# A change to a kernel

A Trainium2 kernel in Tile. Each change is traced through the code before it is run; then its result is given, and at the end why.

## The reference

~~~python
import math
import jax, jax.numpy as jnp
from jax import lax
import numpy as np
D_MODEL = 2048
BATCH = 1
SEQ = 512
DEPTH = 1
DEC_BATCH = 1
DEC_SEQ = 64
PAST_LEN = 512
CHUNK = 64
N_HEADS = 8
HEAD_DIM = 128
ATTN_W = N_HEADS * HEAD_DIM
CONV_GROUPS = 8
CONV_CH = D_MODEL - ATTN_W
CONV_WIDTH = 3
IN_COLS = 3 * ATTN_W + 3 * CONV_CH
D_FF = ((8 * D_MODEL + 3 * 256 - 1) // (3 * 256)) * 256
QBLOCK = 128
EPS = 1e-6
kernel_name = "stick_breaking_shortconv_hybrid_stream_step"
def rmsnorm(x, g):
    xf = x.astype(jnp.float32)
    y = xf * lax.rsqrt(jnp.mean(xf * xf, axis=-1, keepdims=True) + EPS) * g.astype(jnp.float32)
    return y.astype(x.dtype)
def stick_breaking(q, k, v, q_pos, k_pos):
    z = jnp.einsum('bqhd,bkhd->bhqk', q.astype(jnp.float32), k.astype(jnp.float32)) / math.sqrt(HEAD_DIM)
    mask = (k_pos[None, :] < q_pos[:, None])[None, None]
    log_1mb = jnp.where(mask, jax.nn.log_sigmoid(-z), 0.0)
    after = lax.cumsum(log_1mb, axis=3, reverse=True) - log_1mb
    w = jnp.where(mask, jnp.exp(jax.nn.log_sigmoid(z) + after), 0.0)
    return jnp.einsum('bhqk,bkhd->bqhd', w.astype(v.dtype), v)
def stick_breaking_blocks(q, k, v, q_offset):
    B, T, H, Dh = q.shape
    k_pos = jnp.arange(k.shape[1])
    if T <= QBLOCK:
        return stick_breaking(q, k, v, q_offset + jnp.arange(T), k_pos)
    nb = T // QBLOCK
    qb = q.reshape(B, nb, QBLOCK, H, Dh).transpose(1, 0, 2, 3, 4)
    starts = q_offset + jnp.arange(nb) * QBLOCK
    out = lax.map(lambda a: stick_breaking(a[0], k, v, a[1] + jnp.arange(QBLOCK), k_pos), (qb, starts))
    return out.transpose(1, 0, 2, 3, 4).reshape(B, T, H, Dh)
def hybrid_layer(x, k_past, v_past, conv_past, g_norm1, w_in, g_q, g_k, conv_w,
                 g_attn_out, g_conv_out, w_out, g_norm2, w_gate, w_up, w_down):
    B, T, _ = x.shape
    P = k_past.shape[1]
    hn = rmsnorm(x, g_norm1)
    proj = hn @ w_in
    q, k, v, gb, gc, hc = jnp.split(proj, [ATTN_W, 2 * ATTN_W, 3 * ATTN_W,
                                           3 * ATTN_W + CONV_CH, 3 * ATTN_W + 2 * CONV_CH], axis=-1)
    q = rmsnorm(q.reshape(B, T, N_HEADS, HEAD_DIM), g_q)
    k = rmsnorm(k.reshape(B, T, N_HEADS, HEAD_DIM), g_k)
    v = v.reshape(B, T, N_HEADS, HEAD_DIM)
    k_all = jnp.concatenate([k_past.astype(k.dtype), k], axis=1)
    v_all = jnp.concatenate([v_past.astype(v.dtype), v], axis=1)
    o_attn = stick_breaking_blocks(q, k_all, v_all, P).reshape(B, T, ATTN_W)
    u = gc * hc
    padded = jnp.concatenate([conv_past.astype(u.dtype), u], axis=1)
    conv = (conv_w[0] * padded[:, 0:T] + conv_w[1] * padded[:, 1:T + 1]
            + conv_w[2] * padded[:, 2:T + 2])
    o_conv = gb * conv
    new_conv = padded[:, -(CONV_WIDTH - 1):]
    mix = jnp.concatenate([rmsnorm(o_attn, g_attn_out), rmsnorm(o_conv, g_conv_out)], axis=-1)
    x = x + mix @ w_out
    h2 = rmsnorm(x, g_norm2)
    x = x + (jax.nn.silu(h2 @ w_gate) * (h2 @ w_up)) @ w_down
    return x, k, v, new_conv
def setup_inputs(seed: int = 0) -> dict:
    key = jax.random.key(seed)
    ks = jax.random.split(key, 20)
    f32 = jnp.float32
    nrm = lambda k, shape, s: jax.random.normal(k, shape, f32) * s
    return {
        "x_prompt": nrm(ks[0], (BATCH, SEQ, D_MODEL), 1.0),
        "x_sample": nrm(ks[1], (DEC_BATCH, DEC_SEQ, D_MODEL), 1.0),
        "cache_k": nrm(ks[2], (DEPTH, DEC_BATCH, PAST_LEN, N_HEADS, HEAD_DIM), 1.0),
        "cache_v": nrm(ks[3], (DEPTH, DEC_BATCH, PAST_LEN, N_HEADS, HEAD_DIM), 1.0),
        "state_conv": nrm(ks[4], (DEPTH, DEC_BATCH, CONV_WIDTH - 1, CONV_CH), 1.0),
        "g_norm1": 1.0 + nrm(ks[5], (DEPTH, D_MODEL), 0.01),
        "w_in": nrm(ks[6], (DEPTH, D_MODEL, IN_COLS), D_MODEL ** -0.5),
        "g_q": 1.0 + nrm(ks[7], (DEPTH, HEAD_DIM), 0.01),
        "g_k": 1.0 + nrm(ks[8], (DEPTH, HEAD_DIM), 0.01),
        "conv_w": nrm(ks[9], (DEPTH, CONV_WIDTH, CONV_CH), CONV_WIDTH ** -0.5),
        "g_attn_out": 1.0 + nrm(ks[10], (DEPTH, ATTN_W), 0.01),
        "g_conv_out": 1.0 + nrm(ks[11], (DEPTH, CONV_CH), 0.01),
        "w_out": nrm(ks[12], (DEPTH, D_MODEL, D_MODEL), D_MODEL ** -0.5),
        "g_norm2": 1.0 + nrm(ks[13], (DEPTH, D_MODEL), 0.01),
        "w_gate": nrm(ks[14], (DEPTH, D_MODEL, D_FF), D_MODEL ** -0.5),
        "w_up": nrm(ks[15], (DEPTH, D_MODEL, D_FF), D_MODEL ** -0.5),
        "w_down": nrm(ks[16], (DEPTH, D_FF, D_MODEL), D_FF ** -0.5),
    }
def reference(x_prompt, x_sample, cache_k, cache_v, state_conv, g_norm1, w_in, g_q, g_k,
              conv_w, g_attn_out, g_conv_out, w_out, g_norm2, w_gate, w_up, w_down):
    yp, ys = x_prompt, x_sample
    kp_l, vp_l, cp_l, ks_l, vs_l, cs_l = [], [], [], [], [], []
    for l in range(DEPTH):
        wts = (g_norm1[l], w_in[l], g_q[l], g_k[l], conv_w[l], g_attn_out[l], g_conv_out[l],
               w_out[l], g_norm2[l], w_gate[l], w_up[l], w_down[l])
        kp0 = jnp.zeros((yp.shape[0], 0, N_HEADS, HEAD_DIM), yp.dtype)
        cp0 = jnp.zeros((yp.shape[0], CONV_WIDTH - 1, CONV_CH), yp.dtype)
        yp, kp, vp, cp = hybrid_layer(yp, kp0, kp0, cp0, *wts)
        ys, kn, vn, cn = hybrid_layer(ys, cache_k[l], cache_v[l], state_conv[l], *wts)
        kp_l.append(kp); vp_l.append(vp); cp_l.append(cp)
        ks_l.append(kn); vs_l.append(vn); cs_l.append(cn)
    k_prompt = jnp.stack(kp_l); v_prompt = jnp.stack(vp_l); conv_prompt = jnp.stack(cp_l)
    k_sample = jnp.stack(ks_l); v_sample = jnp.stack(vs_l); conv_sample = jnp.stack(cs_l)
    return (yp, ys, k_prompt, v_prompt, conv_prompt, k_sample, v_sample, conv_sample)
_drawn_inputs = setup_inputs
def setup_inputs(seed=0):
    import zlib
    import numpy as np
    out = dict(_drawn_inputs(seed))
    spreads = {}
    factors = {'g_norm1': 3.739,
     'g_q': 8.0,
     'g_k': 5.404,
     'g_attn_out': 47.129,
     'g_conv_out': 43.536,
     'g_norm2': 31.593,
     'state_conv': 3.977}
    for name, (base, spread) in spreads.items():
        noise = np.random.default_rng([zlib.crc32(name.encode()), seed]).standard_normal(out[name].shape)
        drawn = base * np.exp(spread * noise) if base else spread * noise
        out[name] = __import__('jax').numpy.asarray(drawn.astype(out[name].dtype))
    for name, factor in factors.items():
        out[name] = (out[name] * factor).astype(out[name].dtype)
    return out
~~~

## The kernel

This version passes the check below. Parts that the changes do not touch are left out, as marked.

~~~python
import heapq
import math
from contextlib import ExitStack
import concourse.bass as bass
import concourse.tile as tile
from concourse import mybir
from concourse.masks import make_identity
from concourse._compat import with_exitstack
F32 = mybir.dt.float32
F32R = mybir.dt.float32r
AF = mybir.ActivationFunctionType
ALU = mybir.AluOpType
PSUM = bass.MemoryType.PSUM
P = 128
TP = 512
TS = 64
T = TP + TS
HALF = T // 2
HALVES = ((0, HALF), (HALF, T))
D = 2048
KD = D // P
# ... lines 22 to 26 left out
NFF = FF // P
# ... lines 28 to 31 left out
NP = KD // 2
NFP = NFF // 2
# ... lines 34 to 48 left out
NA = len(HEADS_A)
def down_calls():
# ... lines 51 to 56 left out
    assert gone == NFP
    return calls
class Pipeline:
    def __init__(self):
        self.now, self.seq, self.heap = 0, 0, []
    def spawn(self, gen, delay=0):
        self.seq += 1
        heapq.heappush(self.heap, (self.now + delay, self.seq, gen))
    def run_due(self):
        while self.heap and self.heap[0][0] <= self.now:
            gen = heapq.heappop(self.heap)[2]
            try:
                self.spawn(gen, next(gen))
            except StopIteration:
                pass
    def tick(self):
        self.now += 1
        self.run_due()
    def flush(self):
        while self.heap:
            self.now = max(self.now, self.heap[0][0])
            self.run_due()
@with_exitstack
def tile_hybrid_stream_step(
# ... lines 81 to 83 left out
    g_attn_out, g_conv_out, w_out, g_norm2, w_gate, w_up, w_down,
    y_prompt, y_sample, k_prompt, v_prompt, conv_prompt, k_sample, v_sample, conv_sample,
):
    nc = tc.nc
    mm = nc.tensor.matmul
    xp, xs = x_prompt[0], x_sample[0]
    ck, cv = cache_k[0, 0], cache_v[0, 0]
    w_in, w_out, w_gate, w_up, w_down = w_in[0], w_out[0], w_gate[0], w_up[0], w_down[0]
# ... lines 92 to 95 left out
    const = ctx.enter_context(tc.tile_pool(name="const", bufs=1, side="left"))
    wpool = ctx.enter_context(tc.tile_pool(name="wpool", bufs=2, side="left"))
    rpool = ctx.enter_context(tc.tile_pool(name="rpool", bufs=1, side="left"))
    tmp = tc.alloc_tile_pool(name="tmpa", bufs=2, side="left")
    rpad = ctx.enter_context(tc.tile_pool(name="rpad", bufs=1, side="right"))
    rpad.tile([P, 56], F32, name="rpad_t")
    ypool = tc.alloc_tile_pool(name="ypool", bufs=1, reuse_waits="tile", side="right")
    tpool = tc.alloc_tile_pool(name="tpool", bufs=1, reuse_waits="tile", side="right")
    xpool = tc.alloc_tile_pool(name="xpool", bufs=1, side="right")
    lpool = tc.alloc_tile_pool(name="lpool", bufs=1, reuse_waits="tile", side="left")
    xt_dram = tc.dram_tile([KD, P, T], F32, name="xt_dram")
    x2_dram = tc.dram_tile([KD, P, T], F32, name="x2_dram")
    hid_dram = tc.dram_tile([NFP, 2 * FORMS, P, HALF], F32, name="hid_dram")
    qk_dram = tc.dram_tile([NH, 2, P, T], F32, name="qk_dram")
    v_dram = tc.dram_tile([NH, P, 5, P], F32, name="v_dram")
    mixc_dram = tc.dram_tile([NG, P, 2, T], F32, name="mixc_dram")
    ps_pj = ctx.enter_context(tc.tile_pool(name="ps_pj", bufs=3, space=PSUM))
    ps_z = tc.alloc_tile_pool(name="ps_z", bufs=1, space=PSUM)
    def misc(name):
        return ps_z.tile([P, 512], F32, tag="misc", name=name, bufs=2)
    specs = []
    for half in (1, 0):
# ... lines 118 to 128 stand in the diff
    NU = len(gu)
    UNITS.update(enumerate(gu))
    first_block = len(specs)
    ready = []
    raw_tile = {"A": wpool.tile([P, 2, 2048], F32, tag="raw", name="raw_a", bufs=1)}
    def weight_raw(i):
        src, nk, ncol = specs[i]
        raw = raw_tile["A"][:, i % 2, : nk * ncol]
        return raw, raw.rearrange("p (k c) -> p k c", k=nk), src
    def weight_split(i):
        nk, ncol = specs[i][1:]
        hi = wpool.tile([P, 2048], F32R, tag="whi", name=f"whi{i}")[:, : nk * ncol]
        lo = wpool.tile([P, 2048], F32R, tag="wlo", name=f"wlo{i}")[:, : nk * ncol]
        ready.append((hi.rearrange("p (k c) -> p k c", k=nk), lo.rearrange("p (k c) -> p k c", k=nk)))
        return hi, lo
    def weight_parts(raw, hi, lo, a, b, lo_eng):
        nc.scalar.copy(out=hi[:, a:b], in_=raw[:, a:b])
        lo_eng.tensor_tensor(out=lo[:, a:b], in0=raw[:, a:b], in1=hi[:, a:b].bitcast(F32), op=ALU.subtract)
    raws = {}
    def load_weight():
        i = len(raws)
        raws[i], raw3, src = weight_raw(i)
        nc.sync.dma_start(out=raw3, in_=src)
    def split_weight(lo_eng):
        raw = raws[len(ready)]
        n = specs[len(ready)][1] * specs[len(ready)][2]
        hi, lo = weight_split(len(ready))
        for a in range(0, n, 1024):
            weight_parts(raw, hi, lo, a, a + 1024, lo_eng)
    pos = [0]
    def next_weight():
        i = pos[0]
        pos[0] += 1
        end = first_block
        while len(raws) < min(i + 2, end):
            load_weight()
        while len(ready) < min(i + 2, end):
            split_weight(nc.vector)
        while len(raws) < min(i + 3, end):
            load_weight()
        out = ready[i]
        ready[i] = None
        return out
    pipe = Pipeline()
    def product(ps, whi, wlo, csl, frame, nk, a, b):
        for k in range(nk):
            xhi, xlo = frame(k)
            for n, (w_, x_) in enumerate(((whi, xhi), (wlo, xhi), (whi, xlo))):
                mm(ps, w_[:, k, csl], x_[:, a:b], start=(k == 0 and n == 0), stop=(k == nk - 1 and n == 2))
            pipe.tick()
    def split(hi, lo, src, lo_eng=None):
        nc.scalar.copy(out=hi, in_=src)
        (lo_eng or nc.vector).tensor_tensor(out=lo, in0=src, in1=hi.bitcast(F32), op=ALU.subtract)
    def parts(name, bufs=2):
        t = tmp.tile([P, 2, HALF], F32R, tag="hl", name=name, bufs=bufs)
# ... lines 184 to 209 left out
    def col(name, i=0):
        return vec[:, rows[name] + i : rows[name] + i + 1]
    def rsqrt_mean(dst, src, n, width):
        ms = tmp.tile([P, HALF], F32, tag="ms", name="ms", bufs=1)[:, :width]
# ... lines 214 to 223 left out
        mm(ps, oner, src_hi, start=True, stop=False)
        mm(ps, oner, src_lo, start=False, stop=True)
# ... lines 226 to 228 left out
    wanted = [(-NA, 0), (1 - NA, 0), (-NA, 1), (1 - NA, 1)] + [(n, c) for n in range(2 - NA, 0) for c in range(2)]
# ... lines 230 to 237 left out
    hold = []
    def source(n, c):
        kind, i, a, m = UNITS[n]
# ... lines 241 to 248 left out
    def load_columns(gone=(), one=False):
        free.extend(gone)
        while wanted and room(*wanted[0]) and (one or not hold):
            n, c = wanted.pop(0)
            one = False
            src, wide_, m = source(n, c)
            halves = room(n, c)
            for h in halves:
                free.remove(h)
            t = raw_tile[halves[0][0]]
            t = t[:, halves[0][1], :] if len(halves) == 1 else t.rearrange("p h e -> p (h e)")
            t = t[:, : 2 * m * wide_]
            nc.sync.dma_start(out=t.rearrange("p (k e) -> p k e", e=wide_), in_=src)
            if c is None:
                v = t.rearrange("p (j s h c) -> p j s h c", s=2, h=2, c=P)
                region[n, 0], region[n, 1] = (v[:, :, :, 0, :], halves), (v[:, :, :, 1, :], ())
            else:
                region[n, c] = t.rearrange("p (j s c) -> p j s c", s=2, c=P), halves
# ... lines 267 to 269 left out
    spool = [lpool]
    def weight_sums(n):
        st, m, tt = unit[n], UNITS[n][3], nc.vector.tensor_tensor
        st["a21"], st["a22"] = (region[n, 1][0][:, :, q, :] for q in range(2))
        st["s1"] = spool[0].tile([P, NP, P], F32, tag="s1", name="s1")[:, :m]
# ... lines 275 to 283 left out
    def prepare(n, p_):
        st = unit.setdefault(n, {"summed": -1, "split": set()})
        m = UNITS[n][3]
        if p_ == 1:
            st["a11"], st["a12"] = (region[n, 0][0][:, :, q, :] for q in range(2))
        if p_ == 6:
            while st["summed"] not in (6, 3):
                one_sum(n)
        if p_ == 3:
            while st["summed"] != 3:
                one_sum(n)
        src = {1: "a11", 2: "a12", 3: "a12", 4: "a22", 5: "s1", 6: "a11", 7: "a21"}[p_]
        slot_turn[0] += 1
        whl = wpool.tile([P, 2, NP, P], F32R, tag=("whi", "wlo")[slot_turn[0] % 2], name="whl")[:, :, :m]
        split(whl[:, 0], whl[:, 1], st[src])
        operand[n, p_] = whl
        st["split"].add(p_)
        if n >= NGU:
            if p_ == 1:
                summing.append(n)
            if summing and p_ != 2:
                k = summing[0]
                if unit[k]["summed"] != 6 or p_ == 6:
                    one_sum(k)
                if unit[k]["summed"] == 3:
                    summing.pop(0)
            if p_ in (3, 4):
                st["gone"] = st.get("gone", 0) + 1
                if st["gone"] == 2:
                    load_columns(region.pop((n, 0))[1])
            return
        for c, need in enumerate(({1, 2, 6, 3}, {5, 7, 4})):
            if p_ in need and need <= st["split"]:
                load_columns(region.pop((n, c))[1])
    def one_sum(n):
        st = unit[n]
        if "sums" not in st:
            st["sums"] = weight_sums(n)
        st["summed"] = next(st["sums"]) or 0
    def multiply(ps, n, p_, start):
        whl, xs_ = operand.pop((n, p_)), frames(n, p_)
        for j, (xh, xl) in enumerate(xs_):
            for q, (w_, x_) in enumerate(((0, xh), (1, xh), (0, xl))):
                mm(ps, whl[:, w_, j, :], x_, start=(start and j == 0 and q == 0),
                   stop=(j == len(xs_) - 1 and q == 2), skip_group_check=True)
            pipe.tick()
    def frames(n, p_):
        kind, _, a, m = UNITS[n]
        if n < 0:
            return [a_frame(p_, j) for j in range(NP)]
        if kind == "down":
            return [(slots[a + j][p_ - 1][:, 0, :], slots[a + j][p_ - 1][:, 1, :]) for j in range(m)]
        if p_ < 3:
            return h2a[p_ - 1 :: 2]
        if p_ == 3:
            return b22s
        return [(frame_sum(p_, j, 0), frame_sum(p_, j, 1)) for j in range(m)]
    def run(n, p_, early=False):
        st = unit[n]
        kind, fp = UNITS[n][:2]
        def kept(tag):
            t = tmp.tile([P, HALF], F32, tag=tag, name="part", bufs=1)
            nc.scalar.copy(out=t, in_=st["y"])
            return t
        def done(c, i, ps, part=None):
            if n < 0:
                a_finish(n, c, i, ps, part)
            elif kind != "down":
                finish(kind, fp, c, i, ps, part)
            elif n in last:
                store_y(n, c, i)
        def add(c, i, ps, part=None):
            if kind != "down":
                return
            if n in first:
                if part is not None:
                    nc.vector.tensor_tensor(out=acc[fp, c, i], in0=ps, in1=part, op=ALU.add)
                else:
                    nc.scalar.copy(out=acc[fp, c, i], in_=ps)
                return
            if ps is not None:
                nc.vector.tensor_tensor(out=acc[fp, c, i], in0=ps, in1=acc[fp, c, i], op=ALU.add)
            if part is not None:
                nc.gpsimd.tensor_tensor(out=acc[fp, c, i], in0=acc[fp, c, i], in1=part, op=ALU.add)
        if kind == "down" and p_ == 1 and n in first:
            take_blocks(fp)
        later = kind == "down" and n not in first
        if p_ == 1:
            st["y"] = ps_pj.tile([P, HALF], F32, tag="pj", name="psy")
# ... lines 373 to 379 stand in the diff
        elif p_ == 6:
            multiply(st["y"], n, 6, False)
            st["u2"] = kept("ms" if n == NGU - 1 else "t")
            if later:
                add(1, 0, None, st["u2"])
        elif p_ == 7:
            st["w"] = ps_z.tile([P, 512], F32, tag=f"z{n % 2 + 1}", name="psw")[:, :HALF]
            multiply(st["w"], n, 7, True)
            if later:
                add(1, 1, st["w"])
            if "u4" in st:
                done(1, 1, st["w"], st["u4"])
        elif p_ == 5:
            multiply(st["y"], n, 5, False)
            st["u4"] = kept("acc")
            if early:
# ... lines 396 to 399 left out
        elif p_ == 3 and early:
            st["v"] = ps_pj.tile([P, HALF], F32, tag="pj", name="psv")
            multiply(st["v"], n, 3, True)
        elif p_ == 3:
# ... lines 404 to 411 left out
    b11 = xpool.tile([P, NP, 2, HALF], F32R, name="b11")
    bod = xpool.tile([P, NP, 2, 2, HALF], F32R, name="bod")
    b12a = lpool.tile([P, NP - 1, 2, HALF], F32R, tag="rb", name="b12a")
    b12b = lpool.tile([P, 2, HALF], F32R, tag="s1", name="b12b")
    vecs = lpool.tile([P, T + 4], F32, tag="u", name="vecs")
    vraw, g1raw = vecs[:, :P], vecs[:KD, P : 2 * P]
# ... lines 418 to 420 left out
    def a_frame(p_, j):
        if p_ == 1:
            t = b11[:, j]
        elif p_ in (2, 3):
            t = bod[:, j, p_ - 2]
        elif p_ in (5, 6):
# ... lines 427 to 431 left out
    XCH = ((0, 1), (1, 2)) + tuple((k, k + 2) for k in range(2, KD, 2))
# ... lines 433 to 441 left out
        t = tmp.tile([P, 2, HALF], F32, tag="hl", name="xsn", bufs=3).rearrange("p i t -> p (i t)")
# ... lines 443 to 477 left out
    def x_sums(j, tag):
        st = stp[j]
        ev, od = st[:, 0], st[:, 1]
        ge, go = g1c[:, 2 * j : 2 * j + 1], g1c[:, 2 * j + 1 : 2 * j + 2]
        b11s = tmp.tile([P, HALF], F32, tag="ms", name="b11s", bufs=1)
        b22s = tmp.tile([P, HALF], F32, tag="t", name="b22s", bufs=1)
        nc.scalar.activation(out=b11s, in_=ev[:, :HALF], func=AF.Copy, scale=ge)
        nc.scalar.activation(out=b22s, in_=od[:, HALF:], func=AF.Copy, scale=go)
        ta, tb = (tmp.tile([P, 2, HALF], F32, tag=tag, name="tab", bufs=3 if tag == "hl" else 2) for _ in range(2))
        t1, t2, t3, t4 = ta[:, 0], ta[:, 1], tb[:, 0], tb[:, 1]
# ... lines 488 to 491 left out
        two = t12a[j] = tpool.tile([P, 2, 2, HALF], F32R, tag=f"t{j}", name=f"t12a_{j}")
# ... lines 493 to 506 left out
    def e_tile(name):
        return tmp.tile([P, 2, HALF], F32, tag="e", name=name).rearrange("p i t -> p (i t)")
    def hl_tile(name):
        return tmp.tile([P, 2, HALF], F32, tag="hl", name=name, bufs=3).rearrange("p i t -> p (i t)")
    LAG = 3
    with tc.manual_schedule(engines={mybir.EngineType.Activation, mybir.EngineType.DVE, mybir.EngineType.SP}):
        wv = {}
        def raw0(q):
            return raw_tile["A"][:, q // 2, q % 2 * 1024 : (q % 2 + 1) * 1024]
# ... lines 516 to 519 left out
        def split_wv(v, q):
            if q % 2 == 0:
                wv[v, q // 2] = [wpool.tile([P, 2048], F32R, tag=tag, name=tag) for tag in ("whi", "wlo")]
            hi, lo = (t[:, q % 2 * 1024 : (q % 2 + 1) * 1024] for t in wv[v, q // 2])
# ... lines 524 to 546 left out
        v0ps = [[ps_pj.tile([P, HALF], F32, tag="pj", name="pj") if (c, i) != (1, 1) else
                 ps_z.tile([P, 512], F32, tag="z2", name="pjz")[:, :HALF] for i in range(2)] for c in range(2)]
# ... lines 549 to 562 left out
        for kt in range(KD + LAG):
# ... lines 564 to 596 left out
        v1ps = [[ps_z.tile([P, 512], F32, tag=f"z{i}", name="pjz")[:, :HALF] for i in range(2)],
                [ps_pj.tile([P, HALF], F32, tag="pj", name="pj") for i in range(2)]]
        load_columns([("A", 0)])
        for kt in range(KD):
# ... lines 601 to 622 left out
        R1 = rpool.tile([P, T], F32, tag="R", name="R1", bufs=2)
# ... lines 624 to 630 left out
    def tokens(E, dst, dst_s, dram, lag):
# ... lines 632 to 635 left out
        ta = hl_tile("tok")[:, :TP]
        nc.scalar.copy(out=ta, in_=pa)
        ta = ta.rearrange("p (i d) -> p i d", d=P)
# ... lines 639 to 644 left out
        tb = hl_tile("tokz")[:, :P]
# ... lines 646 to 655 left out
    def normed(n, h, c, a, b, s2, E):
        yield 17
        ms = ss = channel_sums(s2[:, 0], s2[:, 1], a, b, "ss")
# ... lines 659 to 681 left out
    def a_done(n, c, i, ps, part):
        kind, g = UNITS[n][:2]
        a, b = HALVES[i]
        if kind in ("v", "qk"):
# ... lines 686 to 695 left out
                s2 = tmp.tile([P, 2, HALF], F32R, tag="hl", name="s2", bufs=3)
# ... lines 697 to 745 left out
        m = tmp.tile([P, 2, HALF], F32R, tag="hl", name="mc", bufs=3)
        src = ps
        if part is not None:
            nc.vector.tensor_tensor(out=o_, in0=ps, in1=part, op=ALU.add)
            src = o_
# ... lines 751 to 753 left out
        if not accc:
            accc.append(rpool.tile([P, T], F32, tag="R", name="accc", bufs=2))
# ... lines 756 to 770 left out
    raw_tile["B"] = lpool.tile([P, 2, 2048], F32, tag="rb", name="raw_b")
# ... lines 772 to 775 left out
    order = [(-NA, 1), (-NA, 2), (1 - NA, 1), (1 - NA, 2), (-NA, 3), (-NA, 6), (-NA, 5), (1 - NA, 3), (-NA, 7), (-NA, 4),
# ... lines 777 to 782 left out
    early = {-NA, 1 - NA, -1}
    mixc = []
    for k_ in range(2, 4):
        prepare(*order[k_])
    for k_, (n, p_) in enumerate(order):
        run(n, p_, n in early)
        if k_ + 4 < len(order):
            prepare(*order[k_ + 4])
            if order[k_ + 4] in ((-2, 3), (-1, 6)):
                load_weight()
        if (n, p_) == (-1, 3):
            xpool.release()
            cpool = tc.alloc_tile_pool(name="cpool", bufs=1, reuse_waits="tile", side="right")
# ... lines 796 to 801 left out
    lpool.release()
    bpool = tc.alloc_tile_pool(name="bpool", bufs=1, reuse_waits="tile", side="left")
# ... lines 804 to 818 left out
    def load_qk(h):
# ... lines 820 to 822 left out
        split(qh, ql, qf[:, :TP])
        split(kh, kl, kf[:, :TP])
# ... lines 825 to 831 left out
    trif = trir.bitcast(F32)
    nc.gpsimd.affine_select(out=m01, in_=onef, compare_op=ALU.is_ge, fill=0.0, base=-1,
                            pattern=[[1, P]], channel_multiplier=-1)
    nc.vector.tensor_scalar(out=mneg, in0=m01, scalar1=-NEG, scalar2=NEG, op0=ALU.mult, op1=ALU.add)
    nc.gpsimd.affine_select(out=s01, in_=onef[:, :TS], compare_op=ALU.is_ge, fill=0.0, base=TS - 1,
                            pattern=[[1, TS]], channel_multiplier=-1)
    nc.gpsimd.memset(s01[:TS, :], 0.0)
    nc.vector.tensor_scalar(out=sneg, in0=s01, scalar1=-NEG, scalar2=NEG, op0=ALU.mult, op1=ALU.add)
    x2t = []
    for j in range(NP):
        x2t.append(ypool.tile([P, 2, T], F32, tag=f"y{j}", name=f"x2_{j}"))
        nc.sync.dma_start(out=x2t[j], in_=xt_dram[2 * j : 2 * j + 2].rearrange("k p t -> p k t"))
    mixa = []
    for h in range(NH):
        t = tpool.tile([P, 2, T], F32R, tag=f"t{h}", name=f"mixa{h}")
# ... lines 847 to 855 stand in the diff
                    ps = ps_pj.tile([P, HALF], F32, tag="pj", name="pjo")
                    product(ps, whi, wlo, slice(j * P, (j + 1) * P), frame, 8, a, b)
                    nc.vector.tensor_tensor(out=ps, in0=ps, in1=R[:, a:b], op=ALU.mult)
                    nc.vector.tensor_tensor(out=x2(kt)[:, a:b], in0=ps, in1=x2(kt)[:, a:b], op=ALU.add)
                if after:
                    after(kt)
    Rc = rpool.tile([P, T], F32, tag="R", name="Rc", bufs=2)
    def group_scale(acc_, R, bufs):
        p_ = []
        for a, b in HALVES:
            s2 = tmp.tile([P, 2, HALF], F32R, tag="hl", name="s2g", bufs=bufs)
            split(s2[:, 0], s2[:, 1], acc_[:, a:b])
            p_.append(s2)
        yield 4
        for s2, (a, b) in zip(p_, HALVES):
            ss = channel_sums(s2[:, 0], s2[:, 1], a, b, "ssg")
            rsqrt_mean(R[:, a:b], ss, 8 * P, HALF)
    def state_out():
        yield 9
        pst = misc("ps_state")
# ... lines 876 to 880 left out
    def softplus(dst, ps, scratch):
        nc.scalar.activation(out=scratch, in_=ps, func=AF.Abs)
        nc.scalar.activation(out=scratch, in_=scratch, func=AF.Exp, scale=-1.0)
# ... lines 884 to 887 left out
    def open_b():
        bt["accA"] = rpool.tile([P, T], F32, tag="R", name="accA", bufs=2)
        hl = [tmp.tile([P, 2, HALF], dt, tag="hl", name="hbl", bufs=3).rearrange("p i t -> p (i t)") for dt in (F32, F32, F32R)]
        e_, v_ = (tmp.tile([P, 2, HALF], F32R, tag="e", name="hbe").rearrange("p i t -> p (i t)")[:, :512] for _ in range(2))
        bt["pr"], bt["sp"] = [pr0, hl[0][:, :384], pr2], hl[1]
        bt["s1h"], bt["s1l"] = (hl[2][:, q * 256 : (q + 1) * 256] for q in range(2))
# ... lines 894 to 898 left out
    def load_v(h):
        nc.sync.dma_start(out=vtok, in_=v_dram[h])
        nc.sync.dma_start(out=cV, in_=cv[:, h, :].rearrange("(i p) d -> p i d", p=P))
        split(bt["v2"][:, 0], bt["v2"][:, 1], vtok[:, 0:2, :])
        split(bt["vh"][2], bt["vl"][2], vtok[:, 2, :])
    def keys_cached():
        kc = misc("kc")
# ... lines 906 to 910 left out
    def attend(h):
# ... lines 912 to 914 left out
        def scores(i):
            kk, q0 = slice(i * P, (i + 1) * P), i * P
# ... lines 917 to 979 left out
        mm(zb[3], trif, pb[3], stop=False, **kw)
        mm(zb[2][:, P:], neg1f, pb[3], stop=False, **kw)
        mm(zb[2], trir, ph[2], stop=False, **kw)
        mm(zb[2], trir, pl[2], stop=True, **kw)
        weights(2)
        yield 4
        mm(zb[1], trir, ph[1], stop=False, **kw)
        mm(zb[1], trir, pl[1], stop=False, **kw)
# ... lines 988 to 991 left out
        mm(zb[0], trir, ph[0], stop=False, **kw)
        mm(zb[0], trir, pl[0], stop=False, **kw)
# ... lines 994 to 996 left out
        hi, lo = mixa[h]
        ga, accA = col("ga", h), bt["accA"]
        sq = [tmp.tile([P, HALF], F32, tag=tag, name="sqa", bufs=1) for tag in ("ms", "t")]
        def mixed(ps, a, b):
            nc.scalar.activation(out=hi[:, a:b], in_=ps, func=AF.Copy, scale=ga)
            nc.vector.scalar_tensor_tensor(out=lo[:, a:b], in0=ps, scalar=ga, in1=hi[:, a:b].bitcast(F32),
                                           op0=ALU.mult, op1=ALU.subtract)
        yield 2
        vh, vl = bt["vh"], bt["vl"]
        po = misc("po")
        mm(po[:, 384:512], vtok[:, 3, :], pb[3], start=True, stop=False, skip_group_check=True)
        for i in (2, 1, 0):
            for n, (a_, b_) in enumerate(((vh, ph), (vl, ph), (vh, pl))):
                mm(po[:, i * P : 512], a_[i], b_[i][:, : 512 - i * P], stop=(i == 0 and n == 2), **kw)
            if i == 2:
                yield 1
                sample_weights()
                yield 2
            elif i == 1:
                yield 3
# ... lines 1017 to 1019 left out
        yield 1
        os_ = misc("os")
        for b in range(5):
            lv = vtok[:, 4, :] if b == 4 else cV[:, b, :]
            mm(os_[:, :P], lv, ws[:, b * TS : b * TS + P], start=(b == 0), stop=(b == 4))
        mixed(os_[:, TS:P], TP, T)
        nc.scalar.activation(out=sq[1][:, TP - HALF :], in_=os_[:, TS:P], func=AF.Square)
        for q, (a, b) in enumerate(HALVES):
# ... lines 1028 to 1034 left out
    def heads():
        yield 9
        open_b()
        yield 3
        for h in range(NH):
            pipe.spawn(attend(h))
            yield PERIOD
    pipe.spawn(group_scale(accc[0], Rc, 3))
    pipe.spawn(state_out())
    pipe.spawn(heads())
    out_proj(lambda k: (mixc[:, k, 0, :], mixc[:, k, 1, :]), Rc)
    pipe.flush()
    accA = bt["accA"]
    cpool.release()
    bpool.release()
    tmp.release()
    tmp = tc.alloc_tile_pool(name="tmp", bufs=2, reuse_waits="tile", side="left")
    lpad = tc.alloc_tile_pool(name="lpad", bufs=1, side="left")
    lpad.tile([P, 64], F32, name="lpad_t")
    Ra = rpool.tile([P, T], F32, tag="R", name="Ra", bufs=2)
    pipe.spawn(group_scale(accA, Ra, 2))
    h2pool = tc.alloc_tile_pool(name="h2pool", bufs=1, reuse_waits="tile", side="left")
    SB = 2 * FORMS
    h2s = [h2pool.tile([P, n * SB, HALF], F32R, tag=f"s{n}", name=f"h2_s{n}") for n in (2, 1)]
    h2z = h2pool.tile([P, 3 * KD - 3 * SB, HALF], F32R, tag="z", name="h2_z")
    places = [h2s[0][:, q, :] for q in range(2 * SB)] + [h2z[:, q, :] for q in range(6)]
# ... lines 1061 to 1136 stand in the diff
    def put_form(fp, n, src):
        if fp == NFP - 1 and n > 3:
            t = spare.pop(0)()
        else:
            t = tmp.tile([P, 2, HALF], F32R, tag="hl", name="form")
        split(t[:, 0], t[:, 1], src)
        q = nc.gpsimd if fp == NFP - 1 else nc.sync
        q.dma_start(out=hid_dram[fp][2 * n - 2 : 2 * n].rearrange("f p t -> p f t"), in_=t.bitcast(F32))
    def put_forms(fp, c, i):
        h = hid[fp]
        def both(a, b, out, op=ALU.subtract):
            (nc.vector if fp else nc.gpsimd).tensor_tensor(out=out, in0=a, in1=b, op=op)
        if (c, i) != (0, 1):
            put_form(fp, {(0, 0): 1, (1, 0): 2, (1, 1): 3}[c, i], h[c, i])
        if "t1" not in h and (0, 0) in h and (0, 1) in h:
            h["t1"] = h[0, 0]
            both(h[0, 1], h[0, 0], h["t1"])
            put_form(fp, 5, h["t1"])
        if "t2" not in h and "t1" in h and (1, 1) in h:
            both(h[0, 1], h[1, 1], h[0, 1])
            put_form(fp, 7, h[0, 1])
            h["t2"] = h[1, 1]
            both(h[1, 1], h["t1"], h["t2"])
            put_form(fp, 6, h["t2"])
        if "t2" in h and (1, 0) in h:
            both(h[1, 0], h["t2"], h[1, 0])
            put_form(fp, 4, h[1, 0])
            del hid[fp]
    def finish(kind, fp, c, i, ps, part=None):
        a, b = HALVES[i]
        if kind == "gate":
            s = gates[c, i] = tmp.tile([P, HALF], F32, tag="r" if i else "y", name="gs")
        else:
            s = tmp.tile([P, HALF], F32, tag="sq", name="ut") if c == i else h2pool.tile([P, HALF], F32, tag="hx", name="ux", bufs=2)
        if part is None:
            nc.vector.tensor_tensor(out=s, in0=ps, in1=R2[:, a:b], op=ALU.mult)
        else:
            nc.vector.tensor_tensor(out=s, in0=ps, in1=part, op=ALU.add)
            nc.vector.tensor_tensor(out=s, in0=s, in1=R2[:, a:b], op=ALU.mult)
        if kind == "gate":
            nc.scalar.activation(out=s, in_=s, func=AF.Silu)
            return
# ... lines 1179 to 1216 stand in the diff
        if n == NGU - 1:
            order += [(n, 3), (n, 4), (n + 1, 1), (n + 1, 2), (n + 1, 6), (n + 1, 7), (n + 1, 5)]
            continue
        if n + 1 < NU:
            order.append((n + 1, 1))
        order += [(n, 3), (n, 4)]
        if n + 1 < NU:
            order += [(n + 1, p_) for p_ in (2, 6, 7, 5)]
    visits = {d: [n for n in range(NGU, NU) if UNITS[n][1] == d] for d in range(DC)}
    first, last = {v[0] for v in visits.values()}, {v[-1] for v in visits.values()}
    residual = {}
    for d, v in visits.items():
        n = next(a for a, b in zip(v, v[1:]) if a >= NGU + 10 and b >= a + 4)
        residual.setdefault(n + 1, []).append(d)
    acc = {}
    down = {}
    def take_blocks(d):
# ... lines 1234 to 1237 left out
        elif d < 3:
            t = down["t"] if d == 1 else ypool.tile([P, 4, HALF], F32, tag=f"y{NP - 1}", name=f"acc{d}")
            four = [t[:, q, :] for q in range(4)]
        elif d < 6:
            four = [pool.tile([P, HALF], F32, tag=tag, name=f"acc{d}", bufs=2)
                    for pool, tag in (((tmp, "y"), (tmp, "r")) if d == 4 else ((tmp, "sq"), (h2pool, "hx")))
                    for _ in range(2)]
        else:
            pool, tag = (tmp, "hl") if d == 6 else (rpool, "R")
            two = [pool.tile([P, 2, HALF], F32, tag=tag, name=f"acc{d}", bufs=2) for _ in range(2)]
            four = [t[:, q, :] for t in two for q in range(2)]
        for q, ap in enumerate(four):
            acc[d, q // 2, q % 2] = ap
    def spare_tile(name, q):
        if name not in down:
            pool, n, tag = {"z": (h2pool, 6, "z"), "t": (tpool, 4, "t12z"), "ax": (down["pool"], 2, "ax")}[name]
            down[name] = pool.tile([P, n, HALF], F32, tag=tag, name=f"acc_{name}")
        return down[name][:, 2 * q : 2 * q + 2, :].bitcast(F32R)
    for name, q in (("ax", 0), ("t", 0), ("t", 1), ("z", 2)):
        spare.append(lambda name=name, q=q: spare_tile(name, q))
    def add_residual(d):
        for c in range(2):
            for i, (a, b) in enumerate(HALVES):
                nc.gpsimd.dma_start(out=acc[d, c, i], in_=x2_dram[2 * d + c][:, a:b], accum_op=ALU.add)
    def load_pair(p):
        q = p % SLOTS
        if q in (3, 6):
            slots[p] = [t34[f][:, q // 6] for f in range(FORMS)]
# ... lines 1266 to 1269 left out
        if q in (2, 4):
            t = t12[:, 1 - q // 4].rearrange("p j f t -> p (j f) t")
# ... lines 1272 to 1275 left out
    def store_y(n, c, i):
        d = UNITS[n][1]
        src, cs, f0 = acc[d, c, i], slice((2 * d + c) * P, (2 * d + c + 1) * P), HALVES[i][0]
# ... lines 1279 to 1285 left out
        def work():
            yield 9
            po = misc("pot")[:, : 3 * P]
            for q in range(3):
                w = min(P, HALF - q * P)
                nc.tensor.transpose(po[:w, q * P : (q + 1) * P], src[:, q * P : q * P + w], ident)
            yield 3
            ob = src[:, : 2 * P].rearrange("p (i c) -> p i c", c=P)
            nc.scalar.copy(out=ob, in_=po[:, : 2 * P].rearrange("p (i c) -> p i c", c=P))
            obs = down["pool"].tile([r, P], F32, tag="obs", name="obs", bufs=2)
            nc.scalar.copy(out=obs, in_=po[:r, 2 * P :])
            yield 4
            if i == 0:
                nc.sync.dma_start(out=yp[: 2 * P, cs].rearrange("(i p) c -> p i c", p=P), in_=ob)
            else:
                put(f0, ob[:, 0, :])
                put(f0 + P, ob[:, 1, :])
            put(f0 + 2 * P, obs)
        pipe.spawn(work())
    turned = {(NGU - 1, 2): (0, 1), (NGU - 1, 6): (2, "w"), (NGU - 1, 7): (3, "w"), (NGU - 1, 5): (4,), (NGU - 1, 3): (5,)}
    PACE = 24
    pairs = []
# ... lines 1308 to 1314 stand in the diff
            hold.append(True)
# ... lines 1316 to 1322 stand in the diff
            if p == "w":
                load_columns(one=True)
            else:
                load_pair(p)
        if (n, p_) == (NGU - 1, 4):
            pairs.append(6)
            since = -16
            hold.clear()
            load_columns()
        if n >= NGU:
            pairs += calls[n - NGU] if p_ == 4 else ()
            since += UNITS[n][3]
            if pairs and since >= PACE:
                load_pair(pairs.pop(0))
                since = 0
# ... lines 1338 to 1341 left out
    pipe.flush()
    mode.close()
    down["pool"].release()
    tpool.release()
    ypool.release()
    w2pool.release()
    ps_z.release()
    h2pool.release()
    lpad.release()
    tmp.release()
_INS = ["x_prompt", "x_sample", "cache_k", "cache_v", "state_conv", "g_norm1", "w_in", "g_q", "g_k", "conv_w",
        "g_attn_out", "g_conv_out", "w_out", "g_norm2", "w_gate", "w_up", "w_down"]
# ... lines 1354 to 1356 left out
def kernel(**inputs):
# ... lines 1358 to 1364 left out
    for name in _INS:
        a = _np.ascontiguousarray(inputs[name])
        arrays[f"in_{name}_dram"] = a
        args.append(nc.dram_tensor(f"in_{name}_dram", a.shape, _mybir.dt.from_np(a.dtype), kind="ExternalInput").ap())
    for i, (shape, dtype) in enumerate(_OUTS):
        dt = _mybir.dt.from_np(_np.dtype(dtype))
        args.append(nc.dram_tensor(f"out_{i}_dram", shape, dt, kind="ExternalOutput").ap())
# ... lines 1372 to 1375 left out
~~~

## The check

Each version is built for the chip and then run in the instruction-level simulator with its race detector on. The run must end, and the outputs must be finite and agree with the reference within bounds. A version can fail by a data race, a semaphore race, a deadlock, NaN or inf, wrong values, a read of memory that it has not written, or a refusal by the build. The simulator fills memory that was never written with NaN and refuses most reads of bytes that still belong to an earlier tile. Tile gives a tile its slot at its first write; tiles of one tag take their slots in the order in which the code first writes them, while other ready work may be reordered; a deadlock over slots is found when the kernel is built. The race detector takes semaphore waits and drains, with what follows from them, as order. Queue order serves between TensorE's matmuls and transposes, except in the row-tile case below; on another engine it does not order a compute instruction's write after an earlier compute instruction's read, whatever the distance. It also counts as data races, when nothing orders them, two engines on one PSUM bank and 32-partition quadrant, reads included; two matmuls from different row tiles of one tiling mode into one bank and quadrant; and two Pool instructions in which different Q7 cores both read or both write the same 16 partitions, the cores being counted from each operand's start partition. A wait on an engine's compute instruction covers its earlier compute instructions. Most reads of SBUF or PSUM bytes last written under another tensor's name are refused, padding included.

## Change 1, to the kernel above

~~~diff
--- before.py
+++ after.py
@@ -118,11 +118,8 @@
         for c in range(D // 256):
             specs.append((w_out[half * AW : (half + 1) * AW, c * 256 : (c + 1) * 256]
                           .rearrange("(k p) c -> p k c", p=P), NH, 256))
-    for w in (w_gate, w_up):
-        for kk in range(2):
-            specs.append((w[kk * 1024 : (kk + 1) * 1024, 0:256].rearrange("(k p) c -> p k c", p=P), 8, 256))
     UNITS = {n - NA: (kind, i, 0, NP) for n, (kind, i) in enumerate(HEADS_A)}
-    gu = [(kind, fp, 0, NP) for fp in range(1, NFP) for kind in ("gate", "up")]
+    gu = [(kind, fp, 0, NP) for fp in range(NFP) for kind in ("gate", "up")]
     NGU = len(gu)
     calls = down_calls()
     gu += [("down", d, a, b - a) for d, a, b in DOWN]
@@ -373,7 +370,8 @@
             multiply(st["y"], n, 1, True)
             st["p1"] = kept("ms")
         elif p_ == 2:
-            x = ps_z.tile([P, 512], F32, tag="z0", name="psx2")[:, :HALF]
+            x = misc("psx2") if n == 1 else ps_z.tile([P, 512], F32, tag="z0", name="psx2")
+            x = x[:, :HALF]
             multiply(x, n, 2, True)
             add(0, 0, x, st["p1"])
             done(0, 0, x, st["p1"])
@@ -847,9 +845,11 @@
         mixa.append((t[:, 0, :], t[:, 1, :]))
     def x2(kt):
         return x2t[kt // 2][:, kt % 2, :]
-    def out_proj(frame, R, after=None):
+    def out_proj(frame, R, after=None, before=None):
         for c in range(D // 256):
             whi, wlo = next_weight()
+            if before:
+                before(c)
             for j in range(2):
                 kt = 2 * c + j
                 for a, b in HALVES:
@@ -1061,76 +1061,96 @@
     places += [h2s[1][:, q, :] for q in range(SB)]
     h2a = [(places[2 * k], places[2 * k + 1]) for k in range(KD)]
     b22s = [(places[2 * k], places[2 * k + 1]) for k in range(KD, KD + NP)]
-    b12pool = tc.alloc_tile_pool(name="b12pool", bufs=1, reuse_waits="tile", side="left")
-    b12h = b12pool.tile([P, NP, HALF], F32R, name="b12h")
-    b12l = b12pool.tile([P, NP, HALF], F32R, name="b12l")
-    acc2 = [b12pool.tile([P, HALF], F32, name=f"acc2_{i}") for i in range(2)]
-    def h2(kt, i):
-        if i == 0:
-            return h2a[kt]
-        return b22s[kt // 2] if kt % 2 else (b12h[:, kt // 2, :], b12l[:, kt // 2, :])
+    w2pool = tc.alloc_tile_pool(name="w2pool", bufs=1, reuse_waits="tile", side="left")
+    spool[0] = w2pool
+    raw_tile["B"] = w2pool.tile([P, 2, 2048], F32, name="raw_b")
+    w2pool.tile([P, NP, P], F32, tag="s1", name="s1_0")
+    apool = tc.alloc_tile_pool(name="apool", bufs=1, reuse_waits="tile", side="left")
+    acc2 = [apool.tile([P, HALF], F32, name=f"acc2_{i}") for i in range(2)]
+    wanted += [(0, 1), (1, 1), (0, 0), (1, 0)] + [(n, c) for n in range(2, NGU) for c in range(2)]
+    wanted += [(n, None) for n in range(NGU, NU)]
+    t12_dram = tc.dram_tile([2, NP, P, 2, HALF], F32, name="t12_dram")
+    t34 = []
+    def frame_sums(j):
+        ev, od = x2(2 * j), x2(2 * j + 1)
+        ge, go = col("g2", 2 * j), col("g2", 2 * j + 1)
+        b11 = tmp.tile([P, HALF], F32, tag="ms", name="b11", bufs=1)
+        b22 = tmp.tile([P, HALF], F32, tag="t", name="b22", bufs=1)
+        nc.scalar.activation(out=b11, in_=ev[:, :HALF], func=AF.Copy, scale=ge)
+        nc.scalar.activation(out=b22, in_=od[:, HALF:], func=AF.Copy, scale=go)
+        t1, t2 = (tmp.tile([P, HALF], F32, tag="y", name="ta") for _ in range(2))
+        t3, t4 = (tmp.tile([P, HALF], F32, tag="r", name="tb") for _ in range(2))
+        nc.vector.scalar_tensor_tensor(out=t1, in0=ev[:, HALF:], scalar=ge, in1=b11, op0=ALU.mult, op1=ALU.subtract)
+        nc.gpsimd.tensor_tensor(out=t2, in0=b22, in1=t1, op=ALU.subtract)
+        nc.vector.scalar_tensor_tensor(out=t3, in0=ev[:, HALF:], scalar=ge, in1=b22, op0=ALU.mult, op1=ALU.subtract)
+        yield 4
+        nc.vector.scalar_tensor_tensor(out=t4, in0=od[:, :HALF], scalar=go, in1=t2, op0=ALU.mult, op1=ALU.subtract)
+        for q, t in enumerate((t1, t2)):
+            form = tmp.tile([P, 2, HALF], F32R, tag="hl", name="t12f")
+            split(form[:, 0], form[:, 1], t)
+            nc.sync.dma_start(out=t12_dram[q, j], in_=form.bitcast(F32))
+        yield 4
+        t34.append(ypool.tile([P, 2, 2, HALF], F32R, tag=f"y{j}", name=f"t34_{j}"))
+        for q, t in enumerate((t3, t4)):
+            split(t34[j][:, q, 0], t34[j][:, q, 1], t)
     def after_b2(kt):
         for i, (a, b) in enumerate(HALVES):
-            hi, lo = h2(kt, i)
             src = x2(kt)[:, a:b]
-            nc.scalar.activation(out=hi, in_=src, func=AF.Copy, scale=col("g2", kt))
-            nc.vector.scalar_tensor_tensor(out=lo, in0=src, scalar=col("g2", kt), in1=hi.bitcast(F32),
-                                           op0=ALU.mult, op1=ALU.subtract)
+            if i == 0 or kt % 2:
+                hi, lo = h2a[kt] if i == 0 else b22s[kt // 2]
+                nc.scalar.activation(out=hi, in_=src, func=AF.Copy, scale=col("g2", kt))
+                nc.vector.scalar_tensor_tensor(out=lo, in0=src, scalar=col("g2", kt), in1=hi.bitcast(F32),
+                                               op0=ALU.mult, op1=ALU.subtract)
             if kt == 0:
                 nc.scalar.activation(out=acc2[i], in_=src, func=AF.Square)
             else:
                 sq = tmp.tile([P, HALF], F32, tag="sq", name="sq2")
                 nc.scalar.activation(out=sq, in_=src, func=AF.Square)
                 nc.gpsimd.tensor_tensor(out=acc2[i], in0=acc2[i], in1=sq, op=ALU.add)
-        if kt % 4 == 3:
-            m = kt // 4
-            for k in (4 * m, 4 * m + 2):
-                nc.sync.dma_start(out=x2_dram[k : k + 2].rearrange("k p t -> p k t"), in_=x2t[k // 2])
-    out_proj(lambda k: mixa[k], Ra, after_b2)
+        if kt % 2:
+            nc.sync.dma_start(out=x2_dram[kt - 1 : kt + 1].rearrange("k p t -> p k t"), in_=x2t[kt // 2])
+            pipe.spawn(frame_sums(kt // 2), 5)
+        if kt == KD - 2:
+            prepare(0, 1)
+            prepare(0, 2)
+            for _ in range(2):
+                one_sum(0)
+    def before_b2(c):
+        if c == 3:
+            load_columns([("B", 0), ("B", 1)])
+        elif c == D // 256 - 2:
+            load_columns([("A", 0)])
+        elif c == D // 256 - 1:
+            load_columns([("A", 1)])
+    out_proj(lambda k: mixa[k], Ra, after_b2, before_b2)
     R2 = rpool.tile([P, T], F32, tag="R", name="R2", bufs=2)
     parts2 = []
     for i in range(2):
         sh, sl = parts("sq2")
         split(sh, sl, acc2[i])
         parts2.append((sh, sl))
+    apool.release()
     def row_scale2():
+        yield 12
         for i, (a, b) in enumerate(HALVES):
             ss = channel_sums(*parts2[i], a, b, "ss2")
             rsqrt_mean(R2[:, a:b], ss, D, HALF)
+    pipe.spawn(row_scale2())
     tpool.release()
     tpool = tc.alloc_tile_pool(name="tpool", bufs=1, reuse_waits="tile", side="right")
     t12 = tpool.tile([P, 2, NP - 1, 2, HALF], F32R, name="t12")
     t12z = tpool.tile([P, 2, 2, HALF], F32R, tag="t12z", name="t12z")
-    t34 = []
+    def load_t12():
+        yield 3
+        for q in (1, 0):
+            nc.sync.dma_start(out=t12[:, q].bitcast(F32), in_=t12_dram[q, : NP - 1].rearrange("j p f t -> p j f t"))
+            yield 6
+        for q in (1, 0):
+            nc.sync.dma_start(out=t12z[:, q].bitcast(F32), in_=t12_dram[q, NP - 1])
+    pipe.spawn(load_t12())
     def frame_sum(p_, j, f):
         q = {5: 0, 6: 1, 7: 0, 4: 1}[p_]
         return t34[j][:, q, f, :] if p_ in (7, 4) else t12[:, q, j, f, :] if j < NP - 1 else t12z[:, q, f, :]
-    turn = [0]
-    def ps_tile(name):
-        turn[0] += 1
-        if turn[0] % 2:
-            return ps_pj.tile([P, HALF], F32, tag="pj", name=name)
-        return ps_z.tile([P, 512], F32, tag=f"z{turn[0] // 2 % 3}", name=name)[:, :HALF]
-    def frame_sums():
-        for j in range(NP):
-            ev, od = x2(2 * j), x2(2 * j + 1)
-            ge, go = col("g2", 2 * j), col("g2", 2 * j + 1)
-            b11 = tmp.tile([P, HALF], F32, tag="ms", name="b11", bufs=1)
-            b22 = tmp.tile([P, HALF], F32, tag="t", name="b22", bufs=1)
-            nc.scalar.activation(out=b11, in_=ev[:, :HALF], func=AF.Copy, scale=ge)
-            nc.scalar.activation(out=b22, in_=od[:, HALF:], func=AF.Copy, scale=go)
-            ta = b12pool.tile([P, 2, HALF], F32, tag="ta", name="ta")
-            tb = b12pool.tile([P, 2, HALF], F32, tag="tb", name="tb")
-            t1, t2, t3, t4 = ta[:, 0], ta[:, 1], tb[:, 0], tb[:, 1]
-            nc.vector.scalar_tensor_tensor(out=t1, in0=ev[:, HALF:], scalar=ge, in1=b11, op0=ALU.mult, op1=ALU.subtract)
-            nc.gpsimd.tensor_tensor(out=t2, in0=b22, in1=t1, op=ALU.subtract)
-            nc.vector.scalar_tensor_tensor(out=t3, in0=ev[:, HALF:], scalar=ge, in1=b22, op0=ALU.mult, op1=ALU.subtract)
-            nc.vector.scalar_tensor_tensor(out=t4, in0=od[:, :HALF], scalar=go, in1=t2, op0=ALU.mult, op1=ALU.subtract)
-            two = t12[:, :, j] if j < NP - 1 else t12z
-            split(two[:, :, 0, :], two[:, :, 1, :], ta)
-            t34.append(ypool.tile([P, 2, 2, HALF], F32R, tag=f"y{j}", name=f"t34_{j}"))
-            split(t34[j][:, :, 0, :], t34[j][:, :, 1, :], tb)
-            yield 9
     gates = {}
     hid = {}
     spare = []
@@ -1179,38 +1199,11 @@
         nc.vector.tensor_tensor(out=s, in0=s, in1=gates.pop((c, i)), op=ALU.mult)
         hid.setdefault(fp, {})[c, i] = s
         put_forms(fp, c, i)
-    def wide(kind, hold=None):
-        pss = {}
-        for kk in range(2):
-            whi, wlo = next_weight()
-            for i, j in ((1, 0), (1, 1), (0, 0), (0, 1)):
-                if kk == 0:
-                    pss[j, i] = ps_tile("pw")
-                for k in range(8):
-                    xh, xl = h2(8 * kk + k, i)
-                    for n, (w_, x_) in enumerate(((whi, xh), (wlo, xh), (whi, xl))):
-                        mm(pss[j, i], w_[:, k, j * P : (j + 1) * P], x_,
-                           start=(kk == 0 and k == 0 and n == 0), stop=(kk == 1 and k == 7 and n == 2))
-                    pipe.tick()
-                if kk == 1:
-                    finish(kind, 0, j, i, pss[j, i])
-            if hold and kk == 0:
-                hold()
-    pipe.spawn(frame_sums(), 20)
-    wanted += [(0, 0), (1, 0), (0, 1), (1, 1)] + [(n, c) for n in range(2, NGU) for c in range(2)]
-    wanted += [(n, None) for n in range(NGU, NU)]
-    wide("gate", row_scale2)
-    load_columns([("A", 0)])
-    wide("up", lambda: load_columns([("A", 1)]))
-    pipe.flush()
-    b12pool.release()
-    w2pool = tc.alloc_tile_pool(name="w2pool", bufs=1, reuse_waits="tile", side="left")
-    spool[0] = w2pool
-    raw_tile["B"] = w2pool.tile([P, 2, 2048], F32, name="raw_b")
-    load_columns([("B", 0), ("B", 1)])
     slots = {}
-    order = [(0, 1), (0, 2), (1, 1), (1, 2), (0, 6), (0, 7), (0, 5), (0, 3), (0, 4), (1, 6), (1, 7), (1, 5)]
-    for n in range(1, NU):
+    order = [(0, 1), (0, 2), (1, 1), (1, 2), (0, 3), (0, 6), (0, 5), (1, 3), (0, 7), (0, 4),
+             (1, 6), (1, 5), (1, 7), (2, 1), (1, 4), (2, 2), (2, 6), (2, 7), (2, 5)]
+    early = {0, 1}
+    for n in range(2, NU):
         if n == NGU - 2:
             order += [(n + 1, 1), (n + 1, 2), (n, 3), (n + 1, 6), (n + 1, 7), (n + 1, 5), (n, 4)]
             continue
@@ -1308,7 +1301,7 @@
     since = 0
     mode = ExitStack()
     AHEAD = 4
-    for k_ in range(AHEAD):
+    for k_ in range(2, AHEAD):
         prepare(*order[k_])
     for k_, (n, p_) in enumerate(order):
         if (n, p_) == (NGU - 1, 1):
@@ -1316,7 +1309,7 @@
             mode.enter_context(tc.manual_schedule(engines={mybir.EngineType.Activation, mybir.EngineType.DVE,
                                                            mybir.EngineType.SP, mybir.EngineType.Pool}))
             down["pool"] = tc.alloc_tile_pool(name="dpool", bufs=1, reuse_waits="tile", side="left")
-        run(n, p_)
+        run(n, p_, n in early)
         if k_ + AHEAD < len(order):
             prepare(*order[k_ + AHEAD])
         for p in turned.get((n, p_), ()):
~~~

### Trace

1. Hunks, in the diff's order.
- Specs: the four w_gate/w_up entries go. `gu` now starts at fp 0, so NGU rises by two.
- `run`, p_ 2: unit 1 takes a `misc` PSUM bank instead of `z0`.
- `out_proj` gains `before(c)`, called after `next_weight()`.
- b12pool becomes w2pool (raw_b, s1) plus apool (acc2). `frame_sums(j)` becomes a task per pair, using tags ms, t, y, r and hl, and storing t1/t2 to the new `t12_dram`. `after_b2` drops the even-kt second half. `before_b2` loads columns. `row_scale2` and `load_t12` become tasks.
- `wide` and its flush go. `order` is rewritten, `early = {0, 1}`, and initial prepares start at 2.

2. Does the weight stream still end correctly? The printed loop gives 2 × 8 = 16 w_out specs. Pass two is i = 8..15. At c = 6, i = 14: `min(i + 2, end)` = 16, so raws and splits 0..15 are all emitted before `before(6)`. Raw 14 sat in A half 0 and was split at c = 5; raw 15 sat in half 1 and was split at c = 6. `load_columns([("A", 0)])` at c = 6 and `("A", 1)` at c = 7 therefore overwrite halves whose readers are already recorded. No `next_weight` follows, so nothing fetches past the specs.

3. Are unit columns present before use? `wanted` begins (0,1), (1,1), (0,0), (1,0). At c = 3 B0/B1 take (0,1), (1,1); c = 6 gives (0,0); c = 7 gives (1,0). At kt = 14, `prepare(0, 1)` and `prepare(0, 2)` read region (0,0), and `one_sum(0)` reads (0,1) for a21/a22. All are loaded. `prepare(1, 1)` after the loop reads (1,0), also loaded. Whether `free` is empty beforehand is on lines left out; the printed code does not show it.

4. Operand slots: whi and wlo have two slots each. At kt = 14 weight 14 has had its last product, and weight 15 holds the other slot of each tag. `slot_turn` alternates tags, so (0,1) and (0,2) take weight 14's two slots, and (1,1), (1,2) take weight 15's. Then each `prepare(order[k_ + 4])` reuses the slot of the operand just multiplied. No wait runs backwards.

5. Task times, with N the tick count after kt = 15. A product gives 8 ticks, so a pair spans 32. `frame_sums(7)` runs at N+5, N+9, N+13. `load_t12` starts at N+1, loads q = 1 at N+4, q = 0 at N+10, and t12z at N+16. Could t12z load before its DRAM bytes are written? The write is emitted at N+9, before N+16. Entries j = 0..6 were emitted by N-23. The first reader, (0,6), is the sixth multiply, at N+40, and `t34[7]` exists from N+13. Layout: q 0 is t1 and q 1 is t2, matching the map `{5: 0, 6: 1, 7: 0, 4: 1}`; shapes are [P,2,HALF] and [P,7,2,HALF] on both sides.

6. Does `t34_j` overwrite x2 early? It shares `y{j}` with x2_j. Its readers (the x2_dram store, the t1..t4 arithmetic, `after_b2`) all precede it in code, so the slot is released only after them. t4 is formed in the middle stage, before t34 is created.

7. Slot deadlock is the sharper question. hl has two slots: sq2_0, sq2_1 written at N, then the two t12f tiles at N+9, while `channel_sums` reads sq2 only at N+13. Chain: t12f waits for the ss2 matmuls; these need only parts2 and a PSUM tile (its line is left out). y has two slots: t1, t2 of j = 7, then gate (0,0) at N+16, which waits for t12f. ms has one: b11, then p1 of unit 0 at N+8, then `rsqrt_mean`'s ms at N+13. That ms waits for the add `in0=ps, in1=part`, which comes later in code and waits for y. The add does not read R2; only the following multiply does. So the chain is ss2 matmul, t12f, y, add, ms, R2, multiply: a line, not a ring. This region is outside the `manual_schedule` regions that order Activation, DVE and SP, so ready work on those engines may pass waiting work.

8. Does R2 have a writer before its first reader in code? Yes: `row_scale2` finishes both halves at N+13, and the first `finish` is at N+16.

9. PSUM. pj has three banks: y0, y1, v0, and v1 at (1,3). By then (0,5) has copied y0 out with `kept("acc")`; lines 396 to 399 are left out, but the same early order 1,2,1,2,3,6,5,3,7,4 stands for phase A. z0 holds unit 0's x; unit 1's x in misc is the third misc tile after the two ss2 tiles, and waits for `rsqrt_mean`, which step 7 resolves. Unit 0's w is z1, unit 1's z2. A misc tile is a [P,512] F32 bank sliced to HALF, legal for the matmul.

10. `kept` tiles: u2(0) in "t" is last read at (0,4), before (1,6). u4(0) in "acc" is read at (0,7), before (1,5). p1(1) follows row_scale2's ms tiles. s1 has one slot: `prepare(0, 5)` precedes `prepare(1, 3)`, whose sums create s1 of unit 1, and `prepare(1, 5)` precedes `prepare(2, 6)`.

11. In-place sums with 3 prepared ahead of 6: `prepare(n, 3)` runs sums to 3, after a11 and a12 were split for 1 and 2. Src 6 still names a11. The sums' own lines are left out.

12. Gates and hidden tiles: gate parts (0,0), (0,1), (1,1), (1,0) come from (0,2), (0,5), (0,7), (0,4); up parts pop at (1,2), (1,5), (1,7), (1,4), each later. Unit 2's gate at (2,2) follows (1,4), so y is free. `put_forms` takes that arrival order: form 1, then 5, then 3, 7, 6, then 2, 4. All seven are stored, and hid[0] is deleted before (3,2) wants sq.

13. The tail of `order`: unit 2's 1, 2, 6, 7, 5 are listed, and the loop from n = 2 adds (3,1), (2,3), (2,4), (3,2) and so on. Each product occurs once. NGU stays even, so z parity at the end is unchanged.

14. Pools: apool is above w2pool and is released first; s1 is in w2pool, so its size is counted under apool. So the new overlap is no larger than the later layout.

15. Reads of dropped data: even-kt second halves are no longer stored in b12, and b22s names only odd kt. `h2`, `ps_tile` and `wide` have no remaining printed caller.

16. Forecast: no fault found. The riskiest new access is t12z read from `t12_dram[q, NP - 1]`, closed by the load at N+16 against the store at N+9. The remaining doubt is a slot deadlock around ms, y and hl, closed by the add that reads `part` without R2, and by the hidden lines of `rsqrt_mean` and the early branch. A pass is expected.

Verdict before the run: it passes the check (chance of passing: 77 in 100).

### Result

The version passed the check. It also gave the right result on a Trainium2 chip.

## Why change 1 passed

A near version produced NaN or inf:

~~~text
NonfiniteError: t12_dram_8841 has 73728 nan elements, 100%
~~~

From that version to this one:

~~~diff
--- before.py
+++ after.py
@@ -1141,10 +1141,12 @@
     t12 = tpool.tile([P, 2, NP - 1, 2, HALF], F32R, name="t12")
     t12z = tpool.tile([P, 2, 2, HALF], F32R, tag="t12z", name="t12z")
-    def load_t12(q):
-        yield (8, 14)[1 - q]
-        nc.sync.dma_start(out=t12[:, q].bitcast(F32), in_=t12_dram[q, : NP - 1].rearrange("j p f t -> p j f t"))
-        nc.sync.dma_start(out=t12z[:, q].bitcast(F32), in_=t12_dram[q, NP - 1])
-    for q in (1, 0):
-        pipe.spawn(load_t12(q))
+    def load_t12():
+        yield 3
+        for q in (1, 0):
+            nc.sync.dma_start(out=t12[:, q].bitcast(F32), in_=t12_dram[q, : NP - 1].rearrange("j p f t -> p j f t"))
+            yield 6
+        for q in (1, 0):
+            nc.sync.dma_start(out=t12z[:, q].bitcast(F32), in_=t12_dram[q, NP - 1])
+    pipe.spawn(load_t12())
     def frame_sum(p_, j, f):
         q = {5: 0, 6: 1, 7: 0, 4: 1}[p_]
~~~

The easiest place to break is the new DRAM round trip for the last pair. The tail of `t12_dram` is stored by `frame_sums(7)`, spawned at tick N with delay 5 and stored after `yield 4`, so at N+9. The single `load_t12` task starts at N+1, loads the seven earlier pairs at N+4 and N+10, and loads `t12z` only after its second `yield 6`, at N+16. The latest of those earlier pairs was stored at N-23.

The near version loaded both parts together: `yield (8, 14)[1 - q]` gives 8 for q = 1, so its `t12z[:, 1]` load also falls at N+9. The heap breaks ties by `seq`. That load task was pushed back at N+1, `frame_sums(7)` at N+5, so the load is emitted first. Tile orders accesses as the code emits them, so the load reads `t12_dram[1, NP - 1]` unwritten. The message counts exactly this slab: 128 × 2 × 288 = 73728 elements, all NaN. The q = 0 load at N+15 was late enough. The deciding rule is the `Pipeline` order in the code plus the checker's NaN fill. Moving the `t12z` loads behind both `yield 6` keeps the store first.

The trace in hindsight. Step 5 decided it: it asked whether `t12z` could load before its DRAM bytes were written and closed that with N+16 against N+9. Recounted, N+4, N+10, N+16, N-23 and the first reader at N+40 all hold. Step 2's 16 weights, step 12's form order and step 14's 36864 and 2304 bytes hold as well.

The pass settles step 7's doubt about a slot ring through `ms`, `y` and `hl`. Steps 3, 7, 9, 10, 11 and 12 leaned partly on unprinted lines: the initial `free`, `channel_sums` and `rsqrt_mean`, the early branch, and the sums. Their conclusions fit the result but are not shown by printed code alone.

To carry over. When a kernel stages data through DRAM between delayed generator tasks, compute the tick of the last store and of each load that covers it, and resolve equal ticks by the heap's sequence number.
